# A change to a kernel

A Trainium2 kernel in raw Bass. Each change is traced through the code before it is run; then its result is given, and at the end why.

## The inputs

From the reference program:

~~~python
D_MODEL = 2048
BATCH = 1
SEQ = 256
DEPTH = 1
DA_HEADS = 4
DA_HD = 64
DA_W = DA_HEADS * 2 * DA_HD
SW_HEADS = 8
SW_KV = 2
SW_HD = 64
WINDOW = 128
SW_QW = SW_HEADS * SW_HD
SW_KW = SW_KV * SW_HD
MB_HEADS = 8
MB_HD = 64
MB_W = MB_HEADS * MB_HD
MB_BLOCK = 256
MB_TOPK = 3
MB_CHUNK = 32
Q_BLOCK = 128
N_BUCKETS = 32
MAX_DIST = 128
N_ATT_HEADS = DA_HEADS + SW_HEADS + MB_HEADS
N_BRANCH = 3
IN_W = 3 * DA_W + SW_QW + 2 * SW_KW + 3 * MB_W + N_BRANCH * D_MODEL
D_FF = 5632
CONV_W = 3
EPS = 1e-6
DEPTH_2 = 2
N_MIXERS = 2
GRID_W = 64
N_META = 16
NORM_EPS = 1e-6
ATTN_HEADS = 16
ATTN_KV_HEADS = 8
ATTN_GROUP = ATTN_HEADS // ATTN_KV_HEADS
ATTN_HEAD_DIM = 128
ATTN_WIDTH = ATTN_HEADS * ATTN_HEAD_DIM
ATTN_KV_WIDTH = ATTN_KV_HEADS * ATTN_HEAD_DIM
ATTN_IN = 2 * ATTN_WIDTH + 2 * ATTN_KV_WIDTH
ROPE_THETA = 10000.0
ROPE_AXIS_DIM = ATTN_HEAD_DIM // 2
GLA_HEADS = 4
GLA_KEY_DIM = D_MODEL // 2
GLA_VALUE_DIM = D_MODEL
GLA_HEAD_K = GLA_KEY_DIM // GLA_HEADS
def setup_inputs(seed=0):
    out = dict(first_inputs(seed))
    for name, value in second_inputs(seed + 1).items():
        if name != "x":
            out[name + "_2"] = value
    return out
def setup_inputs(seed=0):
    import zlib
    import numpy as np
    out = dict(_drawn_inputs(seed))
    spreads = {}
    factors = {'sinks': 4.641,
     'post_ffn_g': 3.465,
     'post_norm_2': 3.469,
     'attn_q_norm_2': 8.0,
     'attn_k_norm_2': 8.0,
     'gla_gk_bias_2': 2.671,
     'gla_o_norm_2': 6.124}
    for name, (base, spread) in spreads.items():
        noise = np.random.default_rng([zlib.crc32(name.encode()), seed]).standard_normal(out[name].shape)
        drawn = base * np.exp(spread * noise) if base else spread * noise
        out[name] = __import__('jax').numpy.asarray(drawn.astype(out[name].dtype))
    for name, factor in factors.items():
        out[name] = (out[name] * factor).astype(out[name].dtype)
    return out
~~~

## The kernel

This version passes the check below. Parts that the changes do not touch are left out, as marked.

~~~python
import math
from contextlib import ExitStack
import numpy as np
import concourse.bass as bass
from concourse import mybir
F32 = mybir.dt.float32
F32R = mybir.dt.float32r
ALU = mybir.AluOpType
ACT = mybir.ActivationFunctionType
AX = mybir.AxisListType
P = 128
D = 2048
KD = D // P
TB = 256
TM = 16
T2 = TB + TM
AS = 320
EPS = 1e-6
DA_HEADS, SW_HEADS, MB_HEADS, HD = 4, 8, 8, 64
# ... lines 20 to 29 left out
AT_HEADS, AT_KV, AT_HD = 16, 8, 128
GRID_W, ROPE_THETA, ROPE_AXIS = 64, 10000.0, 64
GL_HEADS, GL_K, GL_V, GL_RANK, GL_CHUNK = 4, 256, 512, 16, 64
GL_NORMALIZER = 16.0
KT = 8
# ... lines 35 to 41 left out
TRIPS, UNITS, CHUNKS, U0, C0 = {}, {}, {}, {}, {}
_u = _c = 0
for _name, _trips, _units, _chunks in STREAM:
    TRIPS[_name], UNITS[_name], CHUNKS[_name], U0[_name], C0[_name] = _trips, _units, _chunks, _u, _c
# ... lines 46 to 85 left out
    reset = np.ones((P, T2), f32)
# ... lines 87 to 93 left out
def two_blocks_kernel(nc, A, out):
    ctx = ExitStack()
    with ctx:
        place_at = [(nc.sbuf_base + 31) // 32 * 32]
        def sb(name, shape, dt=F32, at_=None):
            size = int(np.prod(shape[1:])) * 4
            off = place_at[0] if at_ is None else at_
            t = nc.alloc_sbuf_tensor_at(name, shape, dt, offset=off)
            if at_ is None:
                place_at[0] = off + (size + 31) // 32 * 32
            return t
# ... lines 105 to 109 left out
        lam = sb("lam", [P, 8])
# ... lines 111 to 121 left out
        ones = sb("ones", [P, P])
# ... lines 123 to 130 left out
        sqm = sb("sqm", [P, KD, TM], at_=tmp_at)
        hm = sb("hm", [P, KD, TM], at_=tmp_at + KD * TM * 4)
        mstat = sb("mstat", [P, 2, TM], at_=tmp_at + 2 * KD * TM * 4)
        R2 = place_at[0] + (128 - place_at[0]) % 256
        LIMIT = nc.sbuf_usable_end
        def region(*parts, base=None):
            off, made = R2 if base is None else base, []
            for name, shape, dt in parts:
                made.append(sb(name, shape, dt, at_=off))
                off += (int(np.prod(shape[1:])) * 4 + 31) // 32 * 32
            assert off <= LIMIT, (parts[0][0], off, LIMIT)
            return made
# ... lines 143 to 146 left out
        mrow, prow, tabx, hots, line, lamv, xsum, xrstd = region(
            ("mrow", [TM, D], F32), ("prow", [P, PAR_GROUPS, P], F32),
            ("tabx", [N_BUCKETS + 1, N_HEADS], F32), ("hots", [N_BUCKETS + 1, 2, LINE], F32),
            ("line", [N_HEADS, 2, LINE], F32), ("lamv", [HD, 6], F32),
            ("xsum", [P, 2], F32), ("xrstd", [P, 2], F32), base=bias_at + N_HEADS * TB * 4)
# ... lines 152 to 160 left out
        osq = sb("osq", [P, 4, TB], F32, at_=bias_at)
# ... lines 162 to 172 left out
        gain2 = sb("gain2", [P, KD, AS], at_=GAIN_AT[2])
        xnorm = [xn] + [sb(f"xn{b}", [P, 2, D], at_=XN_AT[b]) for b in (1, 2, 3)]
        (yT,) = region(("yT", [P, KD, T2], F32))
# ... lines 176 to 197 stand in the diff
        z0lo = sb("z0lo", [P, 4, TB], F32R, at_=z0_at + 4 * 4 * TB)
        yrow = sb("yrow", [P, 2, D], F32, at_=R2)
        orow = sb("orow", [P, 2, D], F32, at_=R2 + KD * T2 * 4)
# ... lines 201 to 203 left out
        bank = ctx.enter_context(nc.psum_tensor("bank", [P, 8, 512], F32))
# ... lines 205 to 259 left out
        raw_loaded = [sem(f"raw_loaded{n}") for n in range(RAW)]
        whi_ready, wlo_ready, tile_pass, acc_free = map(sem, "whi_ready wlo_ready tile_pass acc_free".split())
        x_in = [sem("x_in0"), sem("x_in1")]
        ident_in, meta_in, first_in, small_in, lam_in, hots_in, start_set, table_in = map(
# ... lines 264 to 282 stand in the diff
            sem, "tap2 tap1 gelu_done ff_prod ffhi_ready".split())
        rope_in, qk_sq, qk_sum, qk_root, qk_rstd, qk_normed, qk_cos, qk_sin, qk_done = map(
            sem, "rope_in qk_sq qk_sum qk_root qk_rstd qk_normed qk_cos qk_sin qk_done".split())
        qk_turned = [sem("qk_turned0"), sem("qk_turned1")]
# ... lines 287 to 289 left out
        x_parked, x_back, up_clear, gla_const, z_sum, z_abs, z_min, z_exp, z_ln, z_sub, cum_ready, v3_turned, v3_taken = map(
# ... lines 291 to 347 left out
        VALUE_STEPS = (0, 1, 2, 9, 11, 13)
        VALUE_BANK = (6, 7, 4)
# ... lines 350 to 441 left out
        def _(act):
            def split(u, i=0, n=0):
                if not under(u, i, n, N_UNITS) and isinstance(i, int):
                    return
                ring_waits(act, None, i, u, n, landed=True)
                act.activation(whi[:, u % RING, :], raw[:, u % RAW, :], ACT.Copy).then_inc(whi_ready, 1)
            def trip(ph, i, read_out, before=None, after=None, split_before=0):
                n = UNITS[ph]
                for j in range(n):
                    if before:
                        before(i, j)
                    if j >= split_before:
                        split(U0[ph] + j + LEAD, i, n)
                    chunk, _, ends = chunk_of(ph, j)
                    if ends and read_out:
                        read_out(i, chunk, U0[ph] + j, n)
                    if after:
                        after(i, j)
            def stream(ph, read_out, split_before=0):
                first = 1 if split_before else 0
                if split_before:
                    trip(ph, 0, read_out, split_before=split_before)
                if TRIPS[ph] <= 2:
                    for i in range(first, TRIPS[ph]):
                        trip(ph, i, read_out)
                else:
                    with act.Fori(first, TRIPS[ph]) as i:
                        trip(ph, i, read_out)
# ... lines 470 to 496 left out
            for g in range(4):
                if g + 1 < LEAD:
                    split(g + 1)
                first_hi(g)
            def start_step(i, j):
# ... lines 502 to 513 stand in the diff
                if j == 8:
                    act.wait_ge(par_turned, PAR_GROUPS + 1)
                    act.activation(xm[:, :, :], bank[:, 4, 0:KD * TM].rearrange("p (k t) -> p k t", k=KD), ACT.Copy)\
# ... lines 517 to 556 left out
            def meta_square(n, src):
                if n == 0:
                    act.wait_ge(meta_taken, 1)
                if n == 1:
# ... lines 561 to 567 stand in the diff
            def meta_hi(n):
                act.wait_ge(m_made, n + 1)
                act.activation(meta_columns(ahi), hm[:, :, :], ACT.Copy).then_inc(m_hi, 1)
            def load_gain(b, src, offset, dst):
                act.dma_start(dst, bass.AP(tensor=src.tensor, offset=offset, ap=[[0, P], [P, KD], [1, P]])).then_inc(row_gain, 16)
# ... lines 573 to 606 left out
                return after
# ... lines 608 to 614 stand in the diff
                                       bias=eps, scale=1.0 / P).then_inc(a_root, 1)
                if j == 7:
                    act.wait_ge(a_normed, 1)
                    act.activation(yhi[:, 0:DA_HEADS, :], yn[:, :, :], ACT.Copy).then_inc(ya_hi, 1)
# ... lines 619 to 693 left out
            def feature_out(dst, T, func):
                def read_out(i, chunk, u, n):
                    for t in range(4):
                        passed(u, t + 1, i, n)
                        act.activation(dst[:, bass.ds(i * 4 + t, 1), 0:T], bank[:, t:t + 1, 0:T], func).then_inc(acc_free, 1)
                return read_out
# ... lines 700 to 724 left out
            def values(s):
# ... lines 726 to 734 stand in the diff
                    rows = (P, P, TM)[q]
# ... lines 736 to 738 left out
                    act.activation(p2[0:rows, h % 2, q, :], bank[0:rows, (4, 5, 4)[q], 0:T2], ACT.Exp,
                                   bias=nm2[0:rows, h, q:q + 1], accum_out=sum2[0:rows, h, q:q + 1]).then_inc(p2_ready, 1)
                if second and 1 <= h <= AT_HEADS:
                    hh = h - 1
                    act.wait_ge(p2_turned, 2 * hh + 2)
                    if hh >= 2:
# ... lines 745 to 751 stand in the diff
            def gated_hi(h):
                act.wait_ge(z2_ready, h + 1)
                act.activation(z2_part(0, h), qk2[:, h, :], ACT.Copy).then_inc(z2hi, 1)
# ... lines 755 to 782 left out
            trip("gqk", 0, feature_out(gqk, TB, ACT.Copy), after=later_hi(3))
# ... lines 784 to 799 stand in the diff
                if j == 0:
                    for t in range(4):
                        n = 4 * g + t
                        act.wait_ge(z_sum, n + 1)
                        if g >= 2:
                            act.wait_ge(z_sub, g - 1)
                        act.activation(zabs[:, g % 2, t, :], bank[:, 4 + t, 0:T2], ACT.Abs,
                                       bias=par[:, PAR["gla_gk_bias_2"] + n:PAR["gla_gk_bias_2"] + n + 1]).then_inc(z_abs, 1)
                if j == 2:
                    act.wait_ge(z_abs, 4 * g + 4)
                    act.activation(a, a, ACT.Exp, scale=-1.0).then_inc(z_exp, 1)
# ... lines 811 to 820 stand in the diff
                    values(g - 1, j - 2)
            for g in range(TRIPS["gv"]):
                trip("gv", g, tiles_to(lambda i, chunk, t: vt3[:, i % 2, t, :], T=T2), after=beside_values)
# ... lines 824 to 826 left out
            def head_step(h, lag):
# ... lines 828 to 836 left out
                if lag == -2:
                    if h:
                        act.wait_ge(x_sum, h)
                    for d, l in enumerate((lf, lb)):
                        act.activation(qdec[:, d, :, :], l[:, :, 0:TB], ACT.Exp, scale=SC).then_inc(e_q, 1)
                    act.activation(dec[:, 0, :, :], lf[:, :, GL_CHUNK - 1:TB:GL_CHUNK], ACT.Exp, scale=SC).then_inc(e_dec, 1)
# ... lines 843 to 849 stand in the diff
                        act.dma_start(gainrow[:, :], gain_all).then_inc(gain_in, 16)
# ... lines 851 to 886 left out
        def _(dve):
            def split(u, i=0, n=0):
                if not under(u, i, n, N_UNITS) and isinstance(i, int):
                    return
                dve.wait_ge(whi_ready, at(u + 1, i, n))
                dve.tensor_tensor(wlo[:, u % RING, :], raw[:, u % RAW, :], whi[:, u % RING, :].bitcast(F32),
                                  ALU.subtract).then_inc(wlo_ready, 1)
            def trip(ph, i, read_out=None, before=None, after=None, split_before=0):
                n = UNITS[ph]
                for j in range(n):
                    if before:
                        before(i, j)
                    if j >= split_before:
                        split(U0[ph] + j + LEAD, i, n)
                    chunk, _, ends = chunk_of(ph, j)
                    if ends and read_out:
                        read_out(i, chunk, U0[ph] + j, n)
                    if after:
                        after(i, j)
            def stream(ph, read_out=None, split_before=0):
                first = 1 if split_before else 0
                if split_before:
                    trip(ph, 0, read_out, split_before=split_before)
                if TRIPS[ph] <= 2:
                    for i in range(first, TRIPS[ph]):
                        trip(ph, i, read_out)
                else:
                    with dve.Fori(first, TRIPS[ph]) as i:
                        trip(ph, i, read_out)
# ... lines 916 to 942 left out
            def start_step(i, j):
# ... lines 944 to 948 left out
                if j == 5:
                    dve.wait_ge(lam_in, 16 * 5)
                    dve.tensor_tensor(lamv[:, 4:5], lamv[:, 0:1], lamv[:, 1:2], ALU.mult).then_inc(lam_prod, 1)
# ... lines 952 to 958 stand in the diff
                    dve.tensor_scalar(qkgain[:, 0:AT_HEADS], column("attn_q_norm_2").to_broadcast([P, AT_HEADS]),
                                      AT_HD ** -0.5, None, ALU.mult).then_inc(lam_ready, 1)
                    dve.tensor_scalar(qkgain[:, AT_HEADS:], column("attn_k_norm_2").to_broadcast([P, AT_KV]), 1.0, None,
                                      ALU.mult).then_inc(lam_ready, 1)
# ... lines 963 to 1028 left out
            def rows_out_of(b):
                def read_out(i, chunk, u, n):
                    if 2 * i + chunk < 3:
                        for tt in range(2):
# ... lines 1033 to 1044 stand in the diff
                dve.wait_ge(m_scaled, (n + 1, n + 2)[n > 0])
                dve.tensor_tensor(hm[:, :, :], hm[:, :, :], over_columns(G_PRE[b]), ALU.mult).then_inc(m_made, 1)
            def meta_lo(n):
                dve.wait_ge(m_hi, n)
                dve.tensor_tensor(meta_columns(alo), hm[:, :, :], meta_columns(ahi).bitcast(F32), ALU.subtract)\
                   .then_inc(m_ready, 1)
            def branch_step(m):
# ... lines 1052 to 1095 left out
                if m >= 4 and (m - 4) % 2 and (m - 4) // 2 >= DA_HEADS:
                    unit = (m - 4) // 2
                    dve.wait_ge(yhi_ready, unit - DA_HEADS + 1)
                    dve.tensor_tensor(ylo[:, unit, :], bank[:, 7, 0:TB], yhi[:, unit, :].bitcast(F32), ALU.subtract)\
# ... lines 1100 to 1106 stand in the diff
                    dve.scalar_tensor_tensor(yn[:, :, :], osb[:, :, :], subg[:, 0:1], ors[:, :, :], ALU.mult, ALU.mult)\
# ... lines 1108 to 1190 left out
            def attend(s):
# ... lines 1192 to 1197 left out
                if not second and 2 <= h < AT_HEADS + 2:
                    hh = h - 2
                    dve.wait_ge(o2_ready, hh + 1)
                    dve.tensor_copy(qk2[:, hh, :], bank[:, 7, 0:T2]).then_inc(o2_taken, 1)
                if second and 1 <= h <= AT_HEADS:
                    hh = h - 1
# ... lines 1204 to 1207 left out
                if second and h < AT_HEADS:
                    dve.wait_ge(p2_ready, 3 * h + 3)
                    dve.reciprocal(sum2[:, h, 0:2], sum2[:, h, 0:2]).then_inc(inv2, 1)
                    dve.reciprocal(sum2[0:TM, h, 2:3], sum2[0:TM, h, 2:3]).then_inc(inv2, 1)
                    dve.wait_ge(inv2, 2 * h + 2)
                    for q in range(3):
# ... lines 1214 to 1219 stand in the diff
            dve.wait_ge(rope_in, 32)
# ... lines 1221 to 1236 left out
            def beside_gqk(i, j):
# ... lines 1238 to 1251 left out
                if j == 6:
# ... lines 1253 to 1261 stand in the diff
                    dve.wait_ge(gla_const, 80)
                if j == 0:
                    for t in range(4):
                        n = 4 * g + t
                        dve.wait_ge(z_abs, n + 1)
                        dve.tensor_scalar(cum[:, n, :], bank[:, 4 + t, 0:T2], column("gla_gk_bias_2", n), 0.0, ALU.add,
                                          ALU.min).then_inc(z_min, 1)
                if j == 3:
                    dve.wait_ge(z_ln, g + 1)
                    dve.wait_ge(z_min, 4 * g + 4)
                    dve.tensor_tensor(cum[:, 4 * g:4 * g + 4, :], cum[:, 4 * g:4 * g + 4, :], zabs[:, g % 2, :, :], ALU.subtract)\
                       .then_inc(z_sub, 1)
                if j >= 4:
                    n = 4 * g + j - 4
                    dve.wait_ge(z_sub, g + 1)
                    if n < KT:
                        dve.tensor_tensor_scan(cum[:, n, :], reset[:, :], cum[:, n, :], 0.0, ALU.mult, ALU.add)\
                           .then_inc(cum_ready, 1)
# ... lines 1280 to 1287 stand in the diff
                lf, lb = cum[:, 2 * h:2 * h + 2, :], cum[:, 8 + 2 * h:10 + 2 * h, 0:TB]
# ... lines 1289 to 1319 left out
            def head_step(h, lag):
# ... lines 1321 to 1340 left out
                if lag == 1:
# ... lines 1342 to 1344 left out
                    dve.tensor_copy(blocks(flat, 0, 64, GL_CHUNK, TB + P, GL_CHUNK),
# ... lines 1346 to 1351 stand in the diff
                if lag == 5:
                    dve.wait_ge(o3_rstd, h + 1)
                    for v in range(4):
                        dve.scalar_tensor_tensor(osq3[:, v, :], bank[:, 6 + v // 2, (v % 2) * TB:(v % 2 + 1) * TB],
# ... lines 1356 to 1361 stand in the diff
                        dve.wait_ge(o3_scaled, 4 * h + 4)
                        dve.wait_ge(acc_free, 4 * (C0["gg"] + h + 1))
                        z = gg[:, 4 * h:4 * h + 4, :]
                        dve.tensor_tensor(z, osq3[:, :, :], z, ALU.mult).then_inc(z3_ready, 1)
# ... lines 1366 to 1389 left out
        def _(pe):
# ... lines 1391 to 1455 left out
            def start_step(j):
# ... lines 1457 to 1464 left out
                        turn_parameters(g)
# ... lines 1466 to 1479 stand in the diff
                        mm = pe.transpose(bank[:, 4, k * TM:(k + 1) * TM], mrow[:, k * P:(k + 1) * P], ident[0:TM, 0:TM])
                    mm.then_inc(par_turned, 1)
            def rows_of_unit(ph, b, i, j):
                u, _, begins, ends = unit_begin(ph, i, j)
                c = 2 * i + chunk_of(ph, j)[0]
                k0, nk = unit_tiles(ph, j)
                w = [t[:, u % RING, :].rearrange("p (k n) -> p k n", k=2 if nk == 1 else nk) for t in (whi, wlo)]
                src = (ahi, alo) if b == 1 else (ghi, glo)
# ... lines 1488 to 1501 left out
            def norm_turn(b, g):
# ... lines 1503 to 1505 left out
                turn_rows(xnorm[b], g).then_inc(xn_turned, 1)
            def norm(b):
# ... lines 1508 to 1514 stand in the diff
                if read:
                    pe.wait_ge(acc_free, 4 * (C0[read[0]] + read[1]))
# ... lines 1517 to 1528 left out
                if m >= 2 and ends_job(m - 2):
                    mm_, job = m - 2, job_of(m - 2)
                    src = prob[:, (mm_ if mm_ >= 8 else mm_ - 1) % 4, :]
# ... lines 1532 to 1537 left out
                if m >= 4 and ends_job(m - 4):
# ... lines 1539 to 1545 left out
                    else:
                        r = 64 * (mm_ % 2)
                        o = bank[r:r + 64, 7, 0:TB]
                        if mm_ < 16:
                            kv = (mm_ - 8) // 4
# ... lines 1551 to 1554 left out
                    pe.matmul(o[:, P:TB], v[1], probT[:, job % 2, TB:384], start=False, stop=True).then_inc(o_ready, 1)
            def beside(ph, i, j):
                m = step_beside(ph, i, j)
# ... lines 1558 to 1564 stand in the diff
                                  start=True, stop=True).then_inc(a_summed, 1)
            def qkv(ph):
# ... lines 1567 to 1633 left out
            TOK = ((0, P), (P, P), (TB, TM))
            def turn_values(src, b, tt):
                c0, rows = TOK[tt]
# ... lines 1637 to 1639 left out
            def attend(s):
                h, second = divmod(s, 2)
                for q in ((0, 1), (2,))[second] if h < AT_HEADS else ():
                    c0, rows = TOK[q]
                    if s == 0 and q == 0:
                        pe.wait_ge(qk_done, 24)
                    if q == 0 and h:
# ... lines 1647 to 1652 stand in the diff
                              start=True, stop=True).then_inc(s2_ready, 1)
                if second and 1 <= h <= AT_HEADS:
                    hh = h - 1
                    pe.wait_ge(p2_scaled, 3 * hh + 3)
# ... lines 1657 to 1672 left out
                if not second and 2 <= h < AT_HEADS + 2:
                    hh = h - 2
# ... lines 1675 to 1688 stand in the diff
                        if tt == 0:
                            pe.wait_ge(acc_free, 4 * (C0["av"] + i + 1))
                        if s > 4:
# ... lines 1692 to 1697 stand in the diff
                    features("aqk", i, j, model(T2), T2, None if norms else LO["norm2"])
# ... lines 1699 to 1749 left out
            u, c, _, _ = unit_begin("lr", 0, 0)
            bank_free("lr", c, 0, 0)
            for k in range(KD):
                cols = slice(2 * k * GL_RANK, 2 * (k + 1) * GL_RANK)
                for wp, ap in PASSES:
                    mm = pe.matmul(bank[0:2 * GL_RANK, 0, 0:T2], (whi, wlo)[wp][:, u % RING, cols], ha((ahi, alo)[ap], k, 0, T2),
                                   start=k == 0 and (wp, ap) == (0, 0), stop=k == KD - 1 and wp == 1)
            mm.then_inc(tile_pass, 4)
            def log_decay(g, j):
# ... lines 1759 to 1772 stand in the diff
                pe.wait_ge(z_min, min(16, 4 * g + 8))
                turn_values(vt3[:, g % 2, :, :], VALUE_BANK[tt], tt).then_inc(v3_turned, 1)
            for g in range(TRIPS["gv"]):
                for j in range(UNITS["gv"]):
                    features("gv", g, j, model(T2), T2)
                    log_decay(g, j)
# ... lines 1779 to 1792 left out
            def far_scores(h):
                def score(dst, keys, k0, d, t):
# ... lines 1795 to 1816 left out
            def head_step(h, lag):
# ... lines 1818 to 1820 left out
                    far_scores(h)
# ... lines 1822 to 1833 stand in the diff
                    for v in range(4):
                        pe.wait_ge(o3_sq, 2 * h + v // 2 + 1)
# ... lines 1836 to 1845 left out
            for i in range(TRIPS["gout"]):
                for j in range(UNITS["gout"]):
                    u, _, begins, ends = unit_begin("gout", i, j)
                    n = 2 * i + j // 8
                    k0, nk = unit_tiles("gout", j)
# ... lines 1851 to 1866 left out
        def _(pool):
# ... lines 1868 to 1882 left out
            with pool.Fori(0, TRIPS["up"]) as i:
                for t in range(4):
                    pool.wait_ge(ff_prod, at(t + 1, i, 4))
                    pool.tensor_copy(ghi[:, bass.ds(i * 4 + t, 1), :], pr[:, t % 2:t % 2 + 1, :]).then_inc(ffhi_ready, 1)
# ... lines 1887 to 1892 stand in the diff
                    pool.wait_ge(qk_done, n - 1)
                pool.tensor_tensor(nc2[:, n % 2, :], n2[:, n % 2, :], cos[:, :], ALU.mult).then_inc(qk_cos, 1)
            for h in range(AT_HEADS):
                pool.wait_ge(z2hi, h + 1)
# ... lines 1897 to 1902 stand in the diff
                for d, (t, T) in enumerate(((kendf, T2), (kendb, TB))):
# ... lines 1904 to 1933 left out
~~~

## The check

Each version is built for the chip and then run in the instruction-level simulator with its race detector on. The run must end, and the outputs must be finite and agree with the reference within bounds. A version can fail by a data race, a semaphore race, a deadlock, NaN or inf, wrong values, a read of memory that it has not written, or a refusal by the build. The simulator fills memory that was never written with NaN and refuses most reads of bytes that still belong to an earlier tile.

## Change 1, to the kernel above

~~~diff
--- before.py
+++ after.py
@@ -176,22 +176,24 @@
         ghi, glo, pr = region(("ghi", [P, FT, TB], F32R), ("glo", [P, FT, TB], F32R), ("pr", [P, 2, TB], F32))
         cv = sb("cv", [P, 4, TB], F32, at_=tmp_at)
         FIRST_GATED = 4
-        qk2, v2, gs2, cos, sin, turned2, sq2, rs2, n2, nc2, nm2, sum2, vt2, _, z2hi_first, z2lo_first = region(
-            ("qk2", [P, 24, T2], F32), ("v2", [P, 3, 1024], F32), ("gs2", [P, KD, T2], F32), ("cos", [P, T2], F32),
+        qk2, v2, v2m, gs2, cos, sin, turned2, sq2, rs2, n2, nc2, nm2, sum2, vt2, pT3, _, z2hi_first, z2lo_first = region(
+            ("qk2", [P, 24, T2], F32), ("v2", [P, 2, 1024], F32), ("v2m", [P, 1024], F32R), ("gs2", [P, KD, T2], F32), ("cos", [P, T2], F32),
             ("sin", [P, T2], F32), ("turned2", [P, 2, T2], F32), ("sq2", [P, 2, T2], F32), ("rs2", [P, 2, T2], F32),
             ("n2", [P, 2, T2], F32), ("nc2", [P, 2, T2], F32), ("nm2", [P, AT_HEADS, 3], F32), ("sum2", [P, AT_HEADS, 3], F32), ("vt2", [P, 2, 4, T2], F32),
-            ("z2_pad", [P, 32 + 1216], F32), ("z2hi_first", [P, FIRST_GATED, AS], F32R), ("z2lo_first", [P, FIRST_GATED, AS], F32R))
+            ("pT3", [P, 2, T2], F32R), ("z2_pad", [P, 32 + 1216 - 2 * T2], F32), ("z2hi_first", [P, FIRST_GATED, AS], F32R), ("z2lo_first", [P, FIRST_GATED, AS], F32R))
         p2 = sb("p2", [P, 2, 3, T2], F32, at_=R2 + 4 * (24 * T2 + 3 * 1024 + KD * T2))
-        pT2 = sb("pT2", [P, 2, 3, T2], F32, at_=R2 + 4 * (24 * T2 + 3 * 1024 + KD * T2 + 6 * T2))
-        (gqk, v3, gg, maskf, maskb, reset, vt3, qdec, kinv, kendf, kendb, kfar, kback, sc, scm, osq3) = region(
-            ("gqk", [P, 16, T2], F32), ("v3", [P, 3, D], F32), ("gg", [P, KD, TB], F32), ("maskf", [P, P], F32),
+        pT2 = sb("pT2", [P, 2, 2, T2], F32, at_=R2 + 4 * (24 * T2 + 3 * 1024 + KD * T2 + 6 * T2))
+        (gqk, v3, v3m, gg, maskf, maskb, reset, vt3, qdec, kinv, kendf, kendb, kfar, kback, sc, osq3, scm) = region(
+            ("gqk", [P, 16, T2], F32), ("v3", [P, 2, D], F32), ("v3m", [P, D], F32R), ("gg", [P, KD, TB], F32), ("maskf", [P, P], F32),
             ("maskb", [P, P], F32), ("reset", [P, T2], F32), ("vt3", [P, 2, 4, T2], F32), ("qdec", [P, 2, 2, TB], F32),
             ("kinv", [P, 2, 2, TB], F32), ("kendf", [P, 2, T2], F32), ("kendb", [P, 2, TB], F32), ("kfar", [P, 2, 240], F32),
-            ("kback", [P, 2, 192], F32), ("sc", [P, 2, TB], F32), ("scm", [TM, TB], F32), ("osq3", [P, 4, TB], F32))
+            ("kback", [P, 2, 192], F32), ("sc", [P, 2, TB], F32), ("osq3", [P, 4, TB], F32), ("scm", [P, TB], F32R))
         dec = sb("dec", [P, 2, 2, 4], F32, at_=tmp_at + 2 * T2 * 4)
         gate_at = R2 + 4 * (16 * T2 + 3 * D + KD * TB + 2 * P + T2 + 2 * 4 * T2)
-        lrT = sb("lrT", [2 * GL_RANK, T2], F32, at_=gate_at)
-        up_w = sb("up_w", [2 * GL_RANK, 2, KT * P], F32, at_=gate_at + 2 * T2 * 4)
+        lrT = sb("lrT", [P, T2], F32R, at_=gate_at)
+        up_at = R2 + 4 * (16 * T2 + 3 * D)
+        up_w = sb("up_w", [2 * GL_RANK, 2, KT * P], F32, at_=up_at)
+        up_parts = sb("up_parts", [P, 2, KT * P], F32R, at_=up_at + 4 * 2 * KT * P)
         zabs = sb("zabs", [P, 2, 4, T2], F32, at_=gate_at + 2 * T2 * 4 + 2 * KT * P * 4)
         z0_at = R2 + 4 * (16 * T2 + 3 * D + KD * TB + 2 * P + T2) + 192
         z0hi = sb("z0hi", [P, 4, TB], F32R, at_=z0_at)
@@ -264,19 +266,20 @@
             sem, "ident_in meta_in first_in small_in lam_in hots_in start_set table_in".split())
         xn_ready, xn_turned, par_turned, par_ready, meta_taken = map(
             sem, "xn_ready xn_turned par_turned par_ready meta_taken".split())
-        lam_prod, lam_sum, lam_exp, lam_ready = map(sem, "lam_prod lam_sum lam_exp lam_ready".split())
+        lam_prod, lam_ready = map(sem, "lam_prod lam_ready".split())
         line_sum, line_ready, lines_stored, bias_in = map(sem, "line_sum line_ready lines_stored bias_in".split())
         row_gain, y_turned, y_squared, y_gained, y_sum, y_root, y_rstd, x_updated, xs_squared, xs_sum, xs_root, xs_rstd, \
             hhi_ready, act_ready = map(
                 sem, "row_gain y_turned y_squared y_gained y_sum y_root y_rstd x_updated xs_squared xs_sum xs_root xs_rstd "
                      "hhi_ready act_ready".split())
-        m_squared, m_sum, m_mean, m_root, m_rstd, m_scaled, m_made, m_hi, m_ready = map(
-            sem, "m_squared m_sum m_mean m_root m_rstd m_scaled m_made m_hi m_ready".split())
+        m_root, m_mean, m_rstd, m_scaled, m_made, m_hi, m_ready = map(
+            sem, "m_root m_mean m_rstd m_scaled m_made m_hi m_ready".split())
+        v_low, pT_low, scm_low, up_hi, up_lo = map(sem, "v_low pT_low scm_low up_hi up_lo".split())
         s_ready, s_biased, max_ready, max_sink, p_ready, sink_ready, sum_sink, inv_sum, p_second, p_scaled, \
-            p_turned, pT_ready, o_ready, o_free, yhi_ready, a_out, a_squared, a_summed, a_root, a_rstd, \
+            p_turned, pT_ready, o_ready, o_free, yhi_ready, a_summed, a_root, a_rstd, \
             a_normed, ya_hi, y_done = map(
                 sem, "s_ready s_biased max_ready max_sink p_ready sink_ready sum_sink inv_sum p_second p_scaled "
-                     "p_turned pT_ready o_ready o_free yhi_ready a_out a_squared a_summed a_root a_rstd "
+                     "p_turned pT_ready o_ready o_free yhi_ready a_summed a_root a_rstd "
                      "a_normed ya_hi y_done".split())
         mix_two, mix_part, mix_sum = map(sem, "mix_two mix_part mix_sum".split())
         tap2, tap1, gelu_done, ff_prod, ffhi_ready = map(
@@ -502,12 +505,12 @@
                 if j < 4:
                     first_hi(4 + j)
                 if j == 6:
-                    act.wait_ge(lam_sum, 1)
-                    act.activation(lam[:, 0:2], bank[:, 4, 0:2], ACT.Exp).then_inc(lam_exp, 1)
+                    act.wait_ge(line_sum, 1)
+                    act.activation(lam[:, 0:2], bank[:, 4, 0:2], ACT.Exp).then_inc(line_ready, 1)
                     for w in range(2):
-                        act.wait_ge(line_sum, w + 1)
+                        act.wait_ge(line_sum, w + 2)
                         act.activation(line[:, w, :], bank[0:N_HEADS, 5 + w, 0:LINE], ACT.Copy).then_inc(line_ready, 1)
-                    act.wait_ge(line_ready, 2)
+                    act.wait_ge(line_ready, 3)
                     for w, h0, h1 in ((0, 0, DA_HEADS), (1, DA_HEADS, DA_HEADS + SW_HEADS), (0, DA_HEADS + SW_HEADS, N_HEADS)):
                         act.dma_start(lines_dram[h0:h1, 0:LINE], line[h0:h1, w, :])\
                            .then_inc(lines_stored, 16)
@@ -561,7 +564,7 @@
                     act.wait_ge(acc_free, 4 * (C0["aout"] + 4))
                 if n == 2:
                     act.wait_ge(m_made, 2)
-                act.activation(sqm[:, :, :], src, ACT.Square).then_inc(m_squared, 1)
+                act.activation(sqm[:, :, :], src, ACT.Square).then_inc(m_root, 1)
             def meta_root(n):
                 act.wait_ge(m_mean, n + 1)
                 act.activation(mstat[:, 1, :], bank[:, 4, 0:TM], ACT.Sqrt, bias=eps, scale=1.0 / D).then_inc(m_root, 1)
@@ -608,7 +611,7 @@
             def branch_norm(j):
                 if j == 3:
                     act.wait_ge(o_free, DA_HEADS)
-                    act.activation(osq[:, :, :], osb[:, :, :], ACT.Square).then_inc(a_squared, 1)
+                    act.activation(osq[:, :, :], osb[:, :, :], ACT.Square).then_inc(a_root, 1)
                     for c in range(2):
                         act.wait_ge(a_summed, c + 1)
                         act.activation(ors[:, 2 * c:2 * c + 2, :], bank[:, 4 + c, :].rearrange("p (h t) -> p h t", h=2), ACT.Sqrt,
@@ -726,9 +729,13 @@
                 for n, step in enumerate(VALUE_STEPS):
                     if s == step:
                         i, tt = divmod(n, 3)
-                        rows = (P, P, TM)[tt]
                         act.wait_ge(v2_turned, n + 1)
-                        act.activation(v2[0:rows, tt, i * 512:(i + 1) * 512], bank[0:rows, 7, :], ACT.Copy).then_inc(v2_taken, 1)
+                        if tt < 2:
+                            act.activation(v2[:, tt, i * 512:(i + 1) * 512], bank[:, 7, :], ACT.Copy).then_inc(v2_taken, 1)
+                        else:
+                            act.wait_ge(up_clear, 1)
+                            act.activation(v2m[0:TM, i * 512:(i + 1) * 512], bank[0:TM, 7, :], ACT.Copy)
+                            act.activation(v2m[32:32 + TM, i * 512:(i + 1) * 512], bank[0:TM, 7, :], ACT.Copy).then_inc(v2_taken, 1)
             def attend(s):
                 h, second = divmod(s, 2)
                 for q in ((0, 1), (2,))[second] if h < AT_HEADS else ():
@@ -745,7 +752,9 @@
                         act.wait_ge(o2_ready, hh - 1)
                     act.activation(pT2[:, hh % 2, 0:2, TB:T2], bank[:, 5, 0:2 * TM].rearrange("p (k t) -> p k t", k=2),
                                    ACT.Copy).then_inc(pT2_act, 1)
-                    act.activation(pT2[0:TM, hh % 2, 2, :], bank[0:TM, 5, 2 * TM:2 * TM + T2], ACT.Copy).then_inc(pT2_act, 1)
+                    act.wait_ge(up_clear, 1)
+                    act.activation(pT3[0:TM, hh % 2, :], bank[0:TM, 5, 2 * TM:2 * TM + T2], ACT.Copy)
+                    act.activation(pT3[64:64 + TM, hh % 2, :], bank[0:TM, 5, 2 * TM:2 * TM + T2], ACT.Copy).then_inc(pT2_act, 1)
                 values(s)
                 if s >= 18 and s % 2 == 0 and (s - 18) // 2 < FIRST_GATED:
                     gated_hi((s - 18) // 2)
@@ -784,16 +793,24 @@
             gain_all = bass.AP(tensor=A["post_norm_2"].tensor, offset=D, ap=[[0, P], [1, D]])
             for t, name in ((maskf, "c_mask_f"), (maskb, "c_mask_b"), (reset, "c_reset")):
                 act.dma_start(t[:, :], A[name]).then_inc(gla_const, 16)
-            act.wait_ge(up_clear, 1)
+            act.wait_ge(up_clear, 2)
             for d in range(2):
                 act.dma_start(up_w[d * GL_RANK:(d + 1) * GL_RANK, d, :], A["gla_gk_up_2"][0, d]).then_inc(gla_const, 16)
             act.dma_start(park_dram, xtok[:, :, :].rearrange("p t n -> p (t n)")).then_inc(x_parked, 16)
             trip("gqk", 1, feature_out(gqk, TB, ACT.Copy), after=beside_gqk)
+            R = 2 * GL_RANK
+            def up_high(i, j):
+                if (i, j) == (2, 0):
+                    act.wait_ge(gla_const, 80)
+                    act.activation(up_parts[0:R, :, :], up_w[:, :, :], ACT.Copy)
+                if (i, j) == (2, 3):
+                    act.activation(up_parts[2 * R:3 * R, :, :], up_w[:, :, :], ACT.Copy).then_inc(up_hi, 1)
             for i in range(2, TRIPS["gqk"]):
-                trip("gqk", i, feature_out(gqk, T2, ACT.Copy))
+                trip("gqk", i, feature_out(gqk, T2, ACT.Copy), after=up_high)
             def lr_out(i, chunk, u, n):
                 passed(u, 4, i, n)
-                act.activation(lrT[:, :], bank[0:2 * GL_RANK, 0, 0:T2], ACT.Copy).then_inc(acc_free, 4)
+                act.activation(lrT[0:R, :], bank[0:R, 0, 0:T2], ACT.Copy)
+                act.activation(lrT[R:2 * R, :], bank[0:R, 0, 0:T2], ACT.Copy).then_inc(up_hi, 1)
             stream("lr", lr_out)
             def log_decay(g, j):
                 a = zabs[:, g % 2, :, :]
@@ -811,10 +828,13 @@
                     act.wait_ge(z_exp, g + 1)
                     act.activation(a, a, ACT.Ln, bias=1.0).then_inc(z_ln, 1)
             def values(g, tt):
-                rows = (P, P, TM)[tt]
                 act.wait_ge(v3_turned, 3 * g + tt + 1)
-                act.activation(v3[0:rows, tt, g * 512:(g + 1) * 512], bank[0:rows, VALUE_BANK[tt], :], ACT.Copy)\
-                   .then_inc(v3_taken, 1)
+                if tt < 2:
+                    act.activation(v3[:, tt, g * 512:(g + 1) * 512], bank[:, VALUE_BANK[tt], :], ACT.Copy).then_inc(v3_taken, 1)
+                else:
+                    act.activation(v3m[0:TM, g * 512:(g + 1) * 512], bank[0:TM, VALUE_BANK[tt], :], ACT.Copy)
+                    act.activation(v3m[64:64 + TM, g * 512:(g + 1) * 512], bank[0:TM, VALUE_BANK[tt], :], ACT.Copy)\
+                       .then_inc(v3_taken, 1)
             def beside_values(g, j):
                 log_decay(g, j)
                 if g and 2 <= j < 5:
@@ -843,7 +863,8 @@
                     act.activation(dec[:, 1, :, :], lb[:, :, 0:TB:GL_CHUNK], ACT.Exp, scale=SC).then_inc(e_dec, 1)
                 if lag == 1:
                     act.wait_ge(xm_sum, h + 1)
-                    act.activation(scm[:, :], bank[0:TM, 6, 0:TB], ACT.Copy).then_inc(scm_ready, 1)
+                    act.activation(scm[0:TM, :], bank[0:TM, 6, 0:TB], ACT.Copy)
+                    act.activation(scm[32:32 + TM, :], bank[0:TM, 6, 0:TB], ACT.Copy).then_inc(scm_ready, 1)
                 if lag == 3:
                     act.wait_ge(o3_ready, h + 1)
                     if h == GL_HEADS - 1:
@@ -952,7 +973,7 @@
                     dve.tensor_tensor(lamv[:, 5:6], lamv[:, 2:3], lamv[:, 3:4], ALU.mult).then_inc(lam_prod, 1)
                     dve.tensor_scalar(sinkn[:, :], sinkb[:, :], -1.0, None, ALU.mult).then_inc(lam_ready, 1)
                 if j == 8:
-                    dve.wait_ge(lam_exp, 1)
+                    dve.wait_ge(line_ready, 1)
                     dve.tensor_tensor(lam[:, 2:3], lam[:, 1:2], lam[:, 0:1], ALU.subtract).then_inc(lam_ready, 1)
                     dve.wait_ge(par_ready, PAR_GROUPS)
                     dve.tensor_scalar(subg, column("subln"), 1.0 - LAM_INIT, None, ALU.mult).then_inc(lam_ready, 1)
@@ -1033,12 +1054,12 @@
                             rows_gained(b, 2 * i + chunk, tt)
                 return read_out
             def meta_sum(n):
-                dve.wait_ge(m_squared, n + 1)
-                dve.tensor_reduce(mstat[:, 0, :], sqm[:, :, :].rearrange("p k t -> p t k"), AX.X, ALU.add).then_inc(m_sum, 1)
+                dve.wait_ge(m_root, 2 * n + 1)
+                dve.tensor_reduce(mstat[:, 0, :], sqm[:, :, :].rearrange("p k t -> p t k"), AX.X, ALU.add).then_inc(m_rstd, 1)
             def meta_inverse(n):
-                dve.wait_ge(m_root, n + 1)
+                dve.wait_ge(m_root, 2 * n + 2)
                 dve.reciprocal(mstat[:, 1, :], mstat[:, 1, :]).then_inc(m_rstd, 1)
-                dve.wait_ge(m_rstd, n + 1)
+                dve.wait_ge(m_rstd, 2 * n + 2)
             def meta_norm(n, b):
                 meta_inverse(n)
                 dve.tensor_tensor(hm[:, :, :], xm[:, :, :], over_meta(mstat[:, 1, :]), ALU.mult).then_inc(m_scaled, 1)
@@ -1100,7 +1121,7 @@
                        .then_inc(o_free, 1)
             def branch_norm(j):
                 if 3 <= j < 7:
-                    dve.wait_ge(a_root, (j - 3) // 2 + 1)
+                    dve.wait_ge(a_root, (j - 3) // 2 + 2)
                     dve.reciprocal(ors[:, j - 3, :], ors[:, j - 3, :]).then_inc(a_rstd, 1)
                 if j == 7:
                     dve.wait_ge(a_rstd, 4)
@@ -1214,6 +1235,16 @@
                         rows = (P, P, TM)[q]
                         dve.tensor_scalar(p2[0:rows, h % 2, q, :], p2[0:rows, h % 2, q, :], sum2[0:rows, h, q:q + 1], None,
                                           ALU.mult).then_inc(p2_scaled, 1)
+                if second and 1 <= h <= AT_HEADS:
+                    hh = h - 1
+                    dve.wait_ge(pT2_act, 2 * hh + 2)
+                    dve.tensor_tensor(pT3[32:32 + TM, hh % 2, :], bank[0:TM, 5, 2 * TM:2 * TM + T2],
+                                      pT3[0:TM, hh % 2, :].bitcast(F32), ALU.subtract).then_inc(pT_low, 1)
+                if s in (VALUE_STEPS[2], VALUE_STEPS[5]):
+                    i = VALUE_STEPS.index(s) // 3
+                    dve.wait_ge(v2_taken, 3 * i + 3)
+                    dve.tensor_tensor(v2m[64:64 + TM, i * 512:(i + 1) * 512], bank[0:TM, 7, :],
+                                      v2m[0:TM, i * 512:(i + 1) * 512].bitcast(F32), ALU.subtract).then_inc(v_low, 1)
                 if second and s >= 17:
                     gated((s - 17) // 2)
             trip("aqk", 0, after=later_lo(2))
@@ -1253,9 +1284,19 @@
                     meta_lo(2)
             trip("gqk", 0, after=later_lo(3))
             trip("gqk", 1, after=beside_gqk)
+            R = 2 * GL_RANK
+            def up_low(i, j):
+                if (i, j) == (2, 4):
+                    dve.wait_ge(up_hi, 1)
+                    dve.tensor_tensor(up_parts[R:2 * R, :, :], up_w[:, :, :], up_parts[0:R, :, :].bitcast(F32), ALU.subtract)\
+                       .then_inc(up_lo, 1)
             for i in range(2, TRIPS["gqk"]):
-                trip("gqk", i)
-            stream("lr")
+                trip("gqk", i, after=up_low)
+            def lr_out(i, chunk, u, n):
+                dve.wait_ge(up_hi, 2)
+                dve.tensor_tensor(lrT[2 * R:3 * R, :], bank[0:R, 0, 0:T2], lrT[0:R, :].bitcast(F32), ALU.subtract)\
+                   .then_inc(acc_free, 4)
+            stream("lr", lr_out)
             def log_decay(g, j):
                 if g == 0 and j == 0:
                     dve.wait_ge(x_parked, 16)
@@ -1280,8 +1321,16 @@
                     else:
                         back = cum[:, n, 0:TB][:, ::-1]
                         dve.tensor_tensor_scan(back, reset[:, 0:TB], back, 0.0, ALU.mult, ALU.add).then_inc(cum_ready, 1)
+            def values_low(g):
+                dve.wait_ge(v3_taken, 3 * g + 3)
+                dve.tensor_tensor(v3m[32:32 + TM, g * 512:(g + 1) * 512], bank[0:TM, VALUE_BANK[2], :],
+                                  v3m[0:TM, g * 512:(g + 1) * 512].bitcast(F32), ALU.subtract).then_inc(v_low, 1)
+            def beside_values(g, j):
+                log_decay(g, j)
+                if g and j == 5:
+                    values_low(g - 1)
             for g in range(TRIPS["gv"]):
-                trip("gv", g, after=log_decay)
+                trip("gv", g, after=beside_values)
             def spread(ap, n):
                 return bass.AP(tensor=ap.tensor, offset=ap.offset, ap=[list(d) for d in ap.ap] + [[0, n]])
             def to_ends(h):
@@ -1346,6 +1395,9 @@
                                     bank[0:64, 5, TB:TB + P].rearrange("p (t c) -> p t c", t=2)).then_inc(sc_ready, 1)
                     dve.tensor_copy(blocks(flat, 64, P, 0, TB + P, GL_CHUNK),
                                     bank[64:P, 5, TB:TB + P].rearrange("p (t c) -> p t c", t=2)).then_inc(sc_ready, 1)
+                    dve.wait_ge(scm_ready, h + 1)
+                    dve.tensor_tensor(scm[64:64 + TM, :], bank[0:TM, 6, 0:TB], scm[0:TM, :].bitcast(F32), ALU.subtract)\
+                       .then_inc(scm_low, 1)
                 if lag == 4:
                     dve.wait_ge(o3_root, h + 1)
                     dve.reciprocal(rstd[:, 0:TB], msq[:, 0:TB]).then_inc(o3_rstd, 1)
@@ -1356,6 +1408,8 @@
                                                  column("gla_o_norm_2", v), rstd[:, 0:TB], ALU.mult, ALU.mult)\
                            .then_inc(o3_scaled, 1)
             def gla(i, j):
+                if (i, j) == (0, 0):
+                    values_low(TRIPS["gv"] - 1)
                 for h in reversed(range(GL_HEADS)):
                     head_step(h, 8 * i + j - HEAD_AT[h])
                     if 8 * i + j == GATED_AT[h]:
@@ -1466,14 +1520,14 @@
                 if j == 6:
                     pe.wait_ge(lam_prod, 2)
                     pe.wait_ge(par_ready, 2)
-                    pe.matmul(bank[:, 4, 0:2], ones[0:HD, :], lamv[:, 4:6], start=True, stop=True).then_inc(lam_sum, 1)
+                    pe.matmul(bank[:, 4, 0:2], ones[0:HD, :], lamv[:, 4:6], start=True, stop=True).then_inc(line_sum, 1)
                     pe.wait_ge(hots_in, 48)
                     for w in range(2):
                         pe.wait_ge(par_ready, 3 + w)
                         pe.matmul(bank[0:N_HEADS, 5 + w, 0:LINE], tabx[:, :], hots[:, w, :], start=True, stop=True)\
                           .then_inc(line_sum, 1)
                 if j == 8:
-                    pe.wait_ge(lam_exp, 1)
+                    pe.wait_ge(line_ready, 1)
                     pe.wait_ge(par_ready, PAR_GROUPS)
                     pe.wait_ge(meta_in, 16)
                     for k in range(KD):
@@ -1508,7 +1562,7 @@
                 for g in range(4):
                     norm_turn(b, g)
             def meta_mean(n):
-                pe.wait_ge(m_sum, n + 1)
+                pe.wait_ge(m_rstd, 2 * n + 1)
                 pe.matmul(bank[:, 4, 0:TM], ones[:, :], mstat[:, 0, :], start=True, stop=True).then_inc(m_mean, 1)
             def branch_step(m):
                 read = {0: ("qkva", 2), 4: ("qkva", 3), 8: ("kvb", 1), 16: ("qkvc", 2), 20: ("qkvc", 3)}.get(m)
@@ -1558,7 +1612,7 @@
                 if m is not None:
                     branch_step(m)
                 if ph == "gates" and (i, j) == (1, 3):
-                    pe.wait_ge(a_squared, 1)
+                    pe.wait_ge(a_root, 1)
                     pe.wait_ge(s_biased, 48)
                     for c in range(2):
                         pe.matmul(bank[:, 4 + c, :], ones[:, :], osq[:, 2 * c:2 * c + 2, :].rearrange("p h t -> p (h t)"),
@@ -1647,6 +1701,7 @@
                         pe.wait_ge(p2_ready, 3 * h)
                     if q == 1 and h >= 2:
                         pe.wait_ge(pT2_act, 2 * (h - 1))
+                        pe.wait_ge(pT_low, h - 1)
                     if q == 2:
                         pe.wait_ge(p2_ready, 3 * h + 1)
                     pe.matmul(bank[0:rows, (4, 5, 4)[q], 0:T2], qk2[:, h, c0:c0 + rows], qk2[:, AT_HEADS + h // 2, :],
@@ -1675,14 +1730,16 @@
                     kv = hh // 2
                     pe.wait_ge(pT2_act, 2 * hh + 2)
                     pe.wait_ge(pT2_dve, hh + 1)
+                    pe.wait_ge(pT_low, hh + 1)
                     pe.wait_ge(v2_taken, 3 * (1 + kv // 4))
                     pe.wait_ge(v2_taken, sum(step < s for step in VALUE_STEPS))
+                    pe.wait_ge(v_low, sum(step < s for step in VALUE_STEPS[2::3]))
                     if hh:
                         pe.wait_ge(o2_taken, hh)
-                    for kt, (k0, krows) in enumerate(TOK):
-                        mm = pe.matmul(bank[:, 7, 0:T2], v2[0:krows, kt, kv * P:(kv + 1) * P], pT2[0:krows, hh % 2, kt, :],
-                                       start=kt == 0, stop=kt == 2)
-                    mm.then_inc(o2_ready, 1)
+                    for kt in range(2):
+                        pe.matmul(bank[:, 7, 0:T2], v2[:, kt, kv * P:(kv + 1) * P], pT2[:, hh % 2, kt, :], start=kt == 0, stop=False)
+                    pe.matmul(bank[:, 7, 0:T2], v2m[0:64 + TM, kv * P:(kv + 1) * P], pT3[0:64 + TM, hh % 2, :],
+                              start=False, stop=True).then_inc(o2_ready, 1)
                 for n, step in enumerate(VALUE_STEPS):
                     if s == step:
                         i, tt = divmod(n, 3)
@@ -1692,6 +1749,8 @@
                             pe.wait_ge(o2_taken, (s - 1) // 2 - 1)
                         if n:
                             pe.wait_ge(v2_taken, n)
+                        if n == 3:
+                            pe.wait_ge(v_low, 1)
                         turn_values(vt2[:, i, :, :], 7, tt).then_inc(v2_turned, 1)
             def aqk_trip(i, norms=True):
                 for j in range(UNITS["aqk"]):
@@ -1759,14 +1818,16 @@
                 if j == 0:
                     if g == 0:
                         pe.wait_ge(acc_free, 4 * (C0["lr"] + 1))
-                        pe.wait_ge(gla_const, 80)
+                        pe.wait_ge(up_lo, 1)
                     if g >= 2:
                         pe.wait_ge(v3_taken, 3 * (g - 1))
+                        pe.wait_ge(v_low, 2 + g - 1)
                     for n in range(4 * g, 4 * g + 4):
                         d, k = divmod(n, KT)
                         if n >= 4:
                             pe.wait_ge(z_min, n - 3)
-                        pe.matmul(bank[:, 4 + n % 4, 0:T2], up_w[:, d, k * P:(k + 1) * P], lrT[:, :], start=True, stop=True)\
+                        pe.matmul(bank[:, 4 + n % 4, 0:T2], up_parts[0:6 * GL_RANK, d, k * P:(k + 1) * P], lrT[0:6 * GL_RANK, :],
+                                  start=True, stop=True)\
                           .then_inc(z_sum, 1)
             def values(g, tt):
                 pe.wait_ge(acc_free, 4 * (C0["gv"] + g + 1))
@@ -1822,12 +1883,14 @@
                 if lag == 3:
                     pe.wait_ge(v3_taken, 3 * TRIPS["gv"])
                     pe.wait_ge(sc_ready, 3 * h + 3)
-                    pe.wait_ge(scm_ready, h + 1)
+                    pe.wait_ge(scm_low, h + 1)
+                    pe.wait_ge(v_low, 2 + GL_HEADS)
                     for v in range(4):
                         col = h * GL_V + v * P
-                        for k, (rows, score) in enumerate(((P, sc[:, 0, :]), (P, sc[:, 1, :]), (TM, scm[:, :]))):
-                            mm = pe.matmul(bank[:, 6 + v // 2, (v % 2) * TB:(v % 2 + 1) * TB], v3[0:rows, k, col:col + P], score,
-                                           start=k == 0, stop=k == 2)
+                        o = bank[:, 6 + v // 2, (v % 2) * TB:(v % 2 + 1) * TB]
+                        for k in range(2):
+                            pe.matmul(o, v3[:, k, col:col + P], sc[:, k, :], start=k == 0, stop=False)
+                        mm = pe.matmul(o, v3m[0:64 + TM, col:col + P], scm[0:64 + TM, :], start=False, stop=True)
                     mm.then_inc(o3_ready, 1)
                 if lag == 4:
                     pe.wait_ge(sc_part, 2 * h + 2)
@@ -1887,6 +1950,8 @@
                     pool.wait_ge(ffhi_ready, at(t + 1, i, 4))
                     low(glo[:, bass.ds(i * 4 + t, 1), :], pr[:, t % 2:t % 2 + 1, :], ghi[:, bass.ds(i * 4 + t, 1), :], act_ready)
             pool.wait_ge(rope_in, 32)
+            pool.memset(v2m[0:64 + TM, :].bitcast(F32), 0.0)
+            pool.memset(pT3[0:64 + TM, :, :].bitcast(F32), 0.0).then_inc(up_clear, 1)
             for n in range(24):
                 pool.wait_ge(qk_normed, n + 1)
                 if n >= 2:
@@ -1897,6 +1962,10 @@
                 if h == FIRST_GATED:
                     pool.wait_ge(tile_pass, 4 * U0["aout"])
                 low(z2_part(1, h), qk2[:, h, :], z2_part(0, h), act_ready)
+            pool.wait_ge(y_gained, 8)
+            pool.memset(v3m[0:64 + TM, :].bitcast(F32), 0.0)
+            pool.memset(scm[0:64 + TM, :].bitcast(F32), 0.0)
+            pool.wait_ge(xn_turned, 4 * KD // 2)
             pool.memset(up_w[:, :, :], 0.0).then_inc(up_clear, 1)
             for h in range(GL_HEADS):
                 keys = gqk[:, KT + 2 * h:KT + 2 * h + 2, :]
~~~

### Trace

1. Hunks in order.
- Layout: `v2` loses its third slice to `v2m` (F32R). `pT3` is cut out of `z2_pad`. `v3` splits into `v3`/`v3m`. `scm` becomes F32R on P rows and moves behind `osq3`. `lrT` becomes F32R, `up_w` moves to `up_at`, `up_parts` is new.
- Semaphores: `lam_sum`/`lam_exp` fold into `line_sum`/`line_ready`, `m_squared`/`m_sum` into `m_root`/`m_rstd`, `a_squared` into `a_root`. New: `v_low pT_low scm_low up_hi up_lo`.
- ACT: merged counts; high parts of the meta values, `pT3`, `up_parts`, `lrT`, `v3m`, `scm` are each written twice.
- DVE: merged counts; low parts by subtraction; the `lr` read-out now frees the accumulator.
- PE: merged waits; one stacked 80- or 96-row matmul for the meta or low-rank product.
- Pool: memsets of `v2m`, `pT3`, `v3m`, `scm`, and new waits before the `up_w` memset.

2. Does the stacking give the right sum? `v2m` rows 0/32/64 hold hi, hi, lo; `pT3` holds hi, lo, hi. Products: hh, h·lo, lo·h. `v3m` is hi, lo, hi against `scm` hi, hi, lo: the same three terms. `up_parts` is hi, lo, hi (blocks of 32) against `lrT` hi, hi, lo. All correct; lo·lo is dropped, a tiny error. Rows 16:32 and 48:64 are zero by `pool.memset(...[0:64 + TM...])`. For `up_parts`/`lrT` rows 0:96 are all written.

3. Are the operands legal? Every slice starts at partition 0, 32 or 64. The DVE subtractions take one PSUM input and one SBUF input, both from partition 0; `up_low` takes two SBUF inputs, both from partition 0, so no cross-quadrant pair exists. Pool touches SBUF only. The memsets go through `.bitcast(F32)`, while PE reads F32R; zero is exact, and nothing printed shows a rule against it.

4. Bytes, in floats from `R2`. First layout: `qk2` 0–6528, `v2` to 8576, `v2m` to 9600, `gs2` to 13952, `cos` 13952, `turned2` 14496, `nc2` 16672–17216, `nm2`/`sum2` to 17312, `vt2` to 19488, `pT3` to 20032, pad (704) to 20736, `z2hi_first` to 22016, `z2lo_first` to 23296. The total is unchanged. `p2` is 13952–15584 and `pT2` (4·272) ends at 16672, clear of `pT3`.

5. Second layout: `gqk` to 4352, `v3` to 8448, `v3m` to 10496, `gg` to 14592, `vt3` 15120–17296, `osq3` 21776–22800, `scm` 22800–23056. `up_w` is 10496–12544 and `up_parts` 12544–14592: exactly `gg`. ACT writes `gg` only after a `gg` pass, and PE issued the last decay matmul before that phase. `scm` lies in `z2lo_first`, which matters in step 10.

6. Merged counts. `line_sum`: PE gives 1 for lambda, then 2 and 3; ACT waits 1, 2, 3. `line_ready` reaches 1 only by the exp; the store waits 3. `m_root` for n=0: square 1, root 2. DVE waits 1, PE waits `m_rstd` 1, ACT waits `m_mean`, DVE waits `m_root` 2, then `m_rstd` 2. For n=1: 3, 3, 4, 4. `a_root`: square 1, roots 2 and 3; DVE waits `(j-3)//2+2` = 2,2,3,3; PE waits 1. Each has a single incrementing engine and a dependency chain, so no wait is met by a wrong increment.

7. Attention. At h=1 second, ACT writes `pT3[0:16]` and `[64:80]`, `pT2_act` = 2; DVE waits 2 and writes rows 32:48, `pT_low` = 1. The first ACT copy has no increment; the second copy's increment follows it on a strict FIFO queue. PE scores for h=2 into bank 5 wait `pT_low` 1. At h=16 non-second PE waits `pT_low` 15 for hh=14, before hh=15's transposes overwrite bank 5. For hh=15, PE waits 16. Buffer reuse of `pT3[hh%2]` is behind `o2_ready, hh - 1`. DVE's wait comes after ACT's own step and ACT needs nothing later from DVE, so no cycle forms.

8. `v_low`: DVE at s=2 and s=13 waits `v2_taken` 3 and 6. PE at s=4 needs sum=1; at s=9 (n=3) needs 1; at s=14 needs 2. Bank 7 is therefore not rewritten under the DVE read. In `gv`, lows of group g-1 come at trip g, j=5; PE at g=2 waits `v_low` 3, at g=3 waits 4, which DVE gave in trips 1 and 2. The last low is at `gla(0,0)`; PE at lag 3 waits 6 = 2+4. The PE lines between are left out, but later head work needs DVE's products, issued after the low part.

9. Low-rank path. `up_hi` goes to 1 at (2,3), DVE subtracts at (2,4), `up_lo` 1. In `lr`, ACT raises `up_hi` to 2, DVE writes rows 64:96 and gives `acc_free` 4. PE waits both before `z_sum`. `gv` tiles reuse accumulator banks and wait `acc_free`, so ACT's next increments come after DVE's. ACT's (2,0) needs `gla_const` 80: three constants and two `up_w` loads, behind `up_clear` 2.

10. Are the Pool memsets late enough? `v2m` and `pT3` overlap `ghi`/`glo`; the memset follows `rope_in, 32`, whose tables also land in `glo`, so that load must already follow the down product, at least for the tiles it covers; the issuing wait is left out. Among the first layout's tiles `v3m` overlaps `v2`, `v2m`, `gs2`; for these Pool has passed `z2hi` 16, hence every gate product, and through it the value matmuls. `scm` overlaps `z2lo_first` heads 2 and 3, which PE reads during `aout`. The only guard is `pool.wait_ge(y_gained, 8)`. If `y_gained` rises by eight for each earlier row branch, the guard is already met and the memset races. The increments of `y_gained` are left out; `aout` leaves features in `yT`, which allows a count belonging to it.

11. Can the next wait block? `xn_turned` 32 = 4·8: the start norm has eight groups (`first_hi(g)`, `first_hi(4 + j)`), so four norms give 32. The fourth is turned by `gqk` trip 0, and ACT waits `up_clear` 2 only after that trip. No cycle shows. ACT's later `scm` and `v3m` writes are ordered behind both memsets by `up_clear` 2.

12. Weighing. No certain fault appears on the printed lines; counts, bytes and products close. The riskiest new access is the Pool memset of `scm` over `z2lo_first`, closed only by `pool.wait_ge(y_gained, 8)` with unseen increments. If that count is early, a data race would be met first; a hang is less likely. The forecast is a pass, with that reservation.

Verdict before the run: it passes the check (chance of passing: 66 in 100).

### Result

The version failed with a data race.

~~~text
PsumBankConflict: PSUM bank conflict (core 0): PE WRITE(bank) and the earlier DVE READ(bank) both use PSUM bank 4, partitions 0-31, and nothing orders them: the earlier instruction is DVE instruction #1656 and engine PE is only synchronized with DVE instructions through #1654.
Prior Instruction I-7622 : DVE TensorTensor wait:S[v3_taken]>=9 out=[dt.float32r@v3m_141_set+66560:[[2048, 16], [1, 512]]] in=[dt.float32@bank_set+2048:[[4096, 16], [1, 512]], dt.float32@v3m_141_set+1024:[[2048, 16], [1, 512]]] op=AluOpType.subtract  update:S[v_low]++1
Current Instruction I-18651 :  PE Matmult wait:S[z_min]>=16 out=[dt.float32@bank_set+2048:[[4096, 16], [1, 128]]] in=[dt.float32@ident_59_set:[[128, 128], [1, 128]], dt.float32@vt3_146_set+1344:[[2176, 128], [1, 16]]] start_tensor_calc=True stop_tensor_calc=True is_transpose=True tile_size=(128, 32) tile_position=(0, 0) 
~~~

## Trying a fix

Both message lines concern bank 4. The earlier one waits `v3_taken` 9 and writes `v3m` at 1024, so it is DVE's `values_low(2)`, run in `gv` trip 3 at `j == 5`. The current one reads `vt3` at 1344 = 1088 + 256, so it is PE's transpose in `values(3, 2)`, and `VALUE_BANK[2]` is 4. Its `z_min` 16 comes from DVE's `j == 0` step of trip 3, before that subtraction. PE's last printed `v_low` wait, in `log_decay(3, 0)`, asks for 4 and so covers groups 0 and 1 only. The change added a DVE reader in `values_low` without a matching PE wait. The rewrite needs `v_low` 2 + g: two attention lows and groups 0 to g-1. Inside `values` this guards exactly the bank it reuses; raising the wait in `log_decay(3, 0)` would deadlock.

~~~diff
--- before.py
+++ after.py
@@ -1833,4 +1833,6 @@
                 pe.wait_ge(acc_free, 4 * (C0["gv"] + g + 1))
                 pe.wait_ge(z_min, min(16, 4 * g + 8))
+                if tt == 2:
+                    pe.wait_ge(v_low, 2 + g)
                 turn_values(vt3[:, g % 2, :, :], VALUE_BANK[tt], tt).then_inc(v3_turned, 1)
             for g in range(TRIPS["gv"]):
~~~

For groups 0 to 2 the counts 2, 3 and 4 are already met by earlier waits. Group 3 now waits for 5, which `values_low(2)` gives from `v3_taken` 9, without needing group 3's transpose, so no cycle should form. The remaining risk is the bank 4 read of `values_low(3)` against the first head matmuls, whose waits are partly left out; they likely need DVE products issued after it. Another hidden race is possible, but a pass is more likely. Chance of passing: 82 in 100.

The patched version passed the check.

The run confirms the missing order on bank 4; the patched version was not run on a chip. The patch cures the fault. Its one new order is that group 3's last transpose follows `values_low(2)`. The `log_decay` wait is not "PE's last printed `v_low` wait": `pe.wait_ge(v_low, 2 + GL_HEADS)` at lag 3 follows. The forecast's "likely" on the head matmuls rested on left-out lines.

## Why change 1 failed

The deciding rule is in the Trainium skill's page "PSUM — Partial Sum Buffer": two engines on one bank and quadrant must be ordered. Before the change only ACT read bank 4's meta values, and its in-order queue made its later `acc_free` cover that read; a DVE reader lies outside it. By that page a chip would be harmed if they overlap (`PSUM_COLLISION`, wrong reads); an early overwrite would also spoil the low part.

The trace in hindsight. Step 8 went wrong. It checked "PE at g=2 waits `v_low` 3, at g=3 waits 4" and the lag 3 wait of 6, then stopped. The other writer of bank 4, the transpose in `values`, was never tested against the new DVE read `bank[0:TM, VALUE_BANK[2], :]`.

Listing the bank 4 accesses past the last `log_decay` would have shown it. The wait for 6 at lag 3 comes too late, and it orders the readers of `v3m`, not the writer of the bank.

Step 12 consequently found that "counts, bytes and products close", which the missing order on bank 4 disproves, and ranked the Pool memset of `scm` as the riskiest access. The patched version keeps that memset and its `pool.wait_ge(y_gained, 8)`, and the check reported nothing there. The byte sums of steps 4 and 5 recount correctly.

To carry over. When a change gives a PSUM bank a reader on another engine, list every access that the other engines make to the same bank and quadrant, the last loop trip and the code after it included. Find for each what orders it against the new read: for a later access, a wait on the new reader's semaphore at the right count, or another chain of waits that covers that read.
